# A change to a kernel

A Trainium2 kernel in raw Bass. Each change is traced through the code before it is run; then its result is given, and at the end why.

## The inputs

From the reference program:

~~~python
D_MODEL = 1024
BATCH = 1
SEQ = 256
DEPTH = 2
HEAD_DIM = 64
ROPE_THETA = 500000.0
ROPE_FRAC = 4
EPS = 1e-6
Q_BLOCK = 128
A_WIDTH = D_MODEL // 2
A_GROUPS = 4
A_GDIM = A_WIDTH // A_GROUPS
A_CHUNK = 128
B_HEADS = 8
B_QK_DIM = 32
B_V_DIM = 2 * B_QK_DIM
B_WIDTH = B_HEADS * B_V_DIM
C_WIDTH = D_MODEL // 2
C_KERNEL = 31
D_HEADS = 8
D_KV_GROUPS = 2
D_WIDTH = D_HEADS * HEAD_DIM
CMP_BLOCK = 32
CMP_STRIDE = 16
CMP_HIDDEN = 2 * HEAD_DIM
SLC_BLOCK = 64
SLC_TOPK = 16
WINDOW = 512
MEM_TOKENS = 256
M_HEADS = 4
M_WIDTH = M_HEADS * HEAD_DIM
MIX_WIDTH = A_WIDTH + B_WIDTH + M_WIDTH
EVEN_SPLITS = (A_WIDTH, A_WIDTH, A_WIDTH,
               2 * B_HEADS * B_QK_DIM, 2 * B_HEADS * B_QK_DIM, B_WIDTH, B_WIDTH,
               M_WIDTH, M_WIDTH)
ODD_SPLITS = (C_WIDTH, C_WIDTH, C_WIDTH,
              D_WIDTH, 6 * D_KV_GROUPS * HEAD_DIM, 3 * D_HEADS, D_WIDTH,
              M_WIDTH, M_WIDTH)
EVEN_IN = sum(EVEN_SPLITS)
ODD_IN = sum(ODD_SPLITS)
DEPTH_2 = 1
def setup_inputs(seed=0):
    out = dict(first_inputs(seed))
    for name, value in second_inputs(seed + 1).items():
        if name != "x":
            out[name + "_2"] = value
    return out
def setup_inputs(seed=0):
    import zlib
    import numpy as np
    out = dict(_drawn_inputs(seed))
    spreads = {}
    factors = {'mem_norm': 8.0,
     'l0_a_vnorm': 5.371,
     'l0_b_qnorm': 3.176,
     'l0_b_knorm': 3.023,
     'l0_b_lk1': 3.407,
     'l0_b_lq2': 200.0,
     'l0_b_subln': 3.843,
     'l0_m_qnorm': 8.0,
     'l0_m_knorm': 8.0,
     'l1_c_conv_b': 4.896,
     'l1_c_norm': 3.642,
     'l1_d_qnorm': 8.0,
     'l1_d_knorm': 8.0,
     'l1_d_cmp_pos_k': 21.539,
     'l1_d_cmp_pos_v': 31.072,
     'l1_m_qnorm': 8.0,
     'l1_m_knorm': 8.0,
     'norm1_w_2': 4.024,
     'merge_gate_b_2': 8.0,
     'ret_gn_w_2': 21.809,
     'lru_conv_b_2': 20.762,
     'lru_b_r_2': 49.715,
     'lru_b_i_2': 41.483,
     'norm2_w_2': 13.13,
     'ffn_conv_b_2': 19.313,
     'norm_f_w_2': 22.813}
    for name, (base, spread) in spreads.items():
        noise = np.random.default_rng([zlib.crc32(name.encode()), seed]).standard_normal(out[name].shape)
        drawn = base * np.exp(spread * noise) if base else spread * noise
        out[name] = __import__('jax').numpy.asarray(drawn.astype(out[name].dtype))
    for name, factor in factors.items():
        out[name] = (out[name] * factor).astype(out[name].dtype)
    return out
~~~

## The kernel

This version passes the check below. Parts that the changes do not touch are left out, as marked.

~~~python
from contextlib import ExitStack
import numpy as np
import concourse.bass as bass
from concourse import mybir
F32 = mybir.dt.float32
F32R = mybir.dt.float32r
I32 = mybir.dt.int32
ALU = mybir.AluOpType
ACT = mybir.ActivationFunctionType
AX_X = mybir.AxisListType.X
P = 128
S = 256
T = S // P
D = 1024
KT = D // P
CH = 512
HC = CH // 2
# ... lines 18 to 22 left out
WHOLE_SLOTS = 2 * SPLIT_SLOTS - 1
LEAD = 2
# ... lines 25 to 32 left out
N_CMP = 15
# ... lines 34 to 47 left out
    for name, width in spec:
# ... lines 49 to 51 left out
L0_FILL = ["a_v", "a_u", "a_g", "b_g"]
L1_FILL = ["c_b", "c_a", "c_g", "d_g"]
# ... lines 54 to 65 left out
class Ring:
    def __init__(self, full, free, names):
        self.full, self.free, self.names = full, free, names
        self.index = {n: i for i, n in enumerate(names)}
        self.after = {}
        assert len(self.index) == len(names)
    def slot(self, name):
        return self.index[name] % len(self.full)
    def claim(self, eng, name):
        turn = self.index[name] // len(self.full)
        if turn > 0:
            eng.wait_ge(self.free[self.slot(name)], turn)
    def arrived(self, eng, name):
        eng.wait_ge(self.full[self.slot(name)], self.index[name] // len(self.full) + 1)
    def read(self, eng, name):
        eng.wait_ge(self.free[self.slot(name)], self.index[name] // len(self.full) + 1)
    def filled(self, ins, name):
        ins.then_inc(self.full[self.slot(name)], 1)
    def freed(self, ins, name, eng):
        ins.then_inc(self.free[self.slot(name)], 1)
        self.read(eng, name)
class Milestones:
    def __init__(self, sem, names):
        self.sem, self.names, self.done = sem, names, 0
    def mark(self, ins, name, eng):
        assert self.names[self.done] == name, (self.names[self.done], name)
        self.done += 1
        ins.then_inc(self.sem, 1)
        eng.wait_ge(self.sem, self.done)
    def wait(self, eng, name):
        eng.wait_ge(self.sem, self.names.index(name) + 1)
class Chain:
    def __init__(self, eng, sem):
        self.eng, self.sem, self.count = eng, sem, 0
# ... lines 100 to 102 left out
        self.eng.wait_ge(self.sem, self.count)
class Unit:
    def __init__(self, kind, head, sub=0):
# ... lines 106 to 112 stand in the diff
            self.keys, self.blocks = (P, S), [(0, 0), (1, 0), (1, 1)]
        else:
            self.keys, self.blocks = (S, S), [(0, 0), (0, 1), (1, 0), (1, 1)]
        self.width = sum(self.keys)
    def seg(self, t):
        return slice(self.keys[0] * t, self.keys[0] * t + self.keys[t])
    def cols(self, t, kb):
# ... lines 120 to 126 stand in the diff
def pieces_at(i, n):
    before = fill_after(i - 1, n) // KT if i else 0
# ... lines 129 to 152 left out
def build(nc, early_d, late_d, positions_d, x_d, mem_d, blocks_d, out_d):
# ... lines 154 to 158 left out
    with ExitStack() as ctx:
        def sb(name, shape, dt=F32):
            return ctx.enter_context(nc.sbuf_tensor(name, shape, dt))
        def sem(name):
            return ctx.enter_context(nc.semaphore(name))
        x = sb("x", [P, T, D])
        h_rows = sb("h_rows", [P, T, D])
        rows = sb("rows", [P, T, 4096])
# ... lines 167 to 178 left out
        mkv = attention[:, 0:2048].rearrange("p (l t n) -> p l t n", l=2, t=T)
        mk_t = attention[:, 2048:3072].rearrange("p (l a s) -> p l a s", l=2, a=2)
        mq_t = attention[:, 3072:3584].rearrange("p (a s) -> p a s", a=2)
# ... lines 182 to 189 left out
        q_t = sb("q_t", [P, 4, S])
        k_t = sb("k_t", [P, 4, S])
        logits = sb("logits", [P, 3, 512])
        gate_tmp = logits[:, 2, :].rearrange("p (t n) -> p t n", t=T)
        probs_t = sb("probs_t", [P, 2, 512])
        scratch = sb("scratch", [P, 1024])
        rope_tmp = sb("rope_tmp", [P, 4, P])
        sumsq = sb("sumsq", [P, 64])
        x_sums = sb("x_sums", [P, 6, T])
        coef = sb("coef", [P, T])
# ... lines 200 to 207 stand in the diff
        gates = sb("gates", [P, T, 24])
        conv_in = [rows[:, f // 2, (f % 2) * (S + 30):(f % 2 + 1) * (S + 30)] for f in range(4)]
# ... lines 210 to 212 left out
        hid = sb("hid", [P, 2, 2 * N_CMP])
        kvc = sb("kvc", [P, 2, 2, 64])
        kc_rows = logits[:, 1, 0:256].rearrange("p (g c d) -> p g c d", g=2, d=64)
# ... lines 216 to 228 stand in the diff
            return rows[:, i // 2, c0 + 512 * (i % 2):c0 + 512 * (i % 2 + 1)]
        ident = E("ident")
        ws_masked = E("a_ws_t")
        loaded = {n: sem(f"{n}_loaded") for n in ("early", "mem", "x", "positions", "late")}
# ... lines 233 to 239 left out
        src_full = Milestones(sem("src_full"), ["cmp", "xc", "lru_y"] + [f"mix{i}" for i in range(4)]
                              + [f"ffn{j}" for j in range(2 * FFN_STEPS)])
# ... lines 242 to 258 stand in the diff
        NORMS = [("mem", 2), ("x0", 2), ("mk0", 8), ("q", 32), ("k", 32), ("mq0", 8), ("a_v", 8),
                 ("y_b", 16), ("x1", 2), ("dq", 16), ("mk1", 8), ("dk", 8), ("kc", 2), ("mq1", 8), ("y_c", 2), ("x2", 2), ("gn0", 4), ("gn1", 4),
                 ("x3", 2), ("final", 2)]
        mean_ready = Milestones(sem("mean_ready"), [n for n, _ in NORMS])
        rstd_ready = Milestones(sem("rstd_ready"), [n for n, _ in NORMS])
        squares = Milestones(sem("squares"), ["mem", "x0", "x1", "x2", "x3", "final"])
        lam_dots = sem("lam_dots")
        lam_exp = sem("lam_exp")
        gate_m = Milestones(sem("gate_m"), [0, 1])
        fill_act = Milestones(sem("fill_act"), [(0, k, p) for p in range(8) for k in (("square", "tanh") if p < 4 else ("tanh",))] +
                              [(1, "tanh", p) for p in range(4, 8)])
        fill_poly = Milestones(sem("fill_poly"), [(0, p) for p in range(4)])
        ws_ready = sem("ws_ready")
        rest_done = sem("rest_done")
        x_ready = Milestones(sem("x_ready"), ["x1", "x2", "x3", "final"])
        gates_tanh = sem("gates_tanh")
        hid_tanh = Milestones(sem("hid_tanh"), ["k", "v"])
# ... lines 276 to 305 left out
        def slot_left(eng, part):
            if part > 0:
                last = max(j for j in whole_done if j % WHOLE_SLOTS == part - 1)
                eng.wait_ge(*whole_done[last])
# ... lines 310 to 320 left out
        pv_after = {}
# ... lines 322 to 327 left out
        def _(pe):
# ... lines 329 to 337 left out
            def ends(half, sem_, value):
# ... lines 339 to 344 left out
            def fill(ring, mm, name):
                ring.filled(mm, name)
                ring.after[name] = level()
# ... lines 348 to 401 left out
            def out_rest(layer):
# ... lines 403 to 406 left out
                for c in range(4):
                    ring, bank = out_ring(c)
                    use = (f"out{layer}", c)
                    ring.claim(pe, use)
                    for t in range(T):
                        for k in range(2):
                            mm = products(psum[:, bank + ring.slot(use), t * HC:(t + 1) * HC],
# ... lines 414 to 416 left out
                mm.then_inc(rest_done, 1)
                ends(half, rest_done, layer + 1)
            def out_project(layer, early_k, turn_others):
                late_k = [k for k in range(KT) if k not in early_k]
                def add(c, ks):
                    ring, bank = out_ring(c)
                    use = (f"out{layer}", c)
                    w = half_view(use)
                    for t in range(T):
                        for k in ks:
                            mm = products(psum[:, bank + ring.slot(use), t * HC:(t + 1) * HC],
# ... lines 428 to 437 left out
                add(0, late_k)
                add(1, late_k)
# ... lines 440 to 467 stand in the diff
            normed.wait(pe, "mem")
            for j in range(4):
                turn_pair(f"mem{j}", lambda a, t: rows[:, t, (2 * j + a) * P:(2 * j + a + 1) * P])
# ... lines 471 to 488 left out
            normed.wait(pe, "mq0")
# ... lines 490 to 493 left out
            chunk_read(pe, "kv0")
            def operands0(u):
# ... lines 496 to 527 stand in the diff
                xpose.claim(pe, f"z{t}")
                for g in range(4):
                    mm = nc.tensor.matmul(psum[:, XPOSE_BANK + xpose.slot(f"z{t}"), g * P:(g + 1) * P],
# ... lines 531 to 555 left out
            normed.wait(pe, "dq")
# ... lines 557 to 559 left out
            src_full.wait(pe, "cmp")
# ... lines 561 to 582 left out
            for c in range(2):
                mm = nc.tensor.transpose(psum[:, XPOSE_BANK + xpose.slot("hid_t"), c * 2 * N_CMP:(c + 1) * 2 * N_CMP],
# ... lines 585 to 588 left out
            for c in range(2):
                for g in range(2):
                    at = (2 * c + g) * 64
                    mm = nc.tensor.matmul(psum[0:N_CMP, XPOSE_BANK + xpose.slot("kvc"), at:at + 64],
# ... lines 593 to 597 left out
            for g in range(2):
                mm = nc.tensor.transpose(psum[:, XPOSE_BANK + xpose.slot("kc"), g * 16:(g + 1) * 16],
                                         kc_rows[0:16, g].rearrange("p a d -> p (a d)"), ident[0:16, 0:16])
            fill(xpose, mm, "kc")
            normed.wait(pe, "mq1")
# ... lines 603 to 605 left out
            chunk_read(pe, "dkv2")
            def operands1(u):
# ... lines 608 to 621 stand in the diff
                for f in range(4):
                    mm = nc.tensor.transpose(psum[:, XPOSE_BANK + xpose.slot(f"yc{t}"), f * P:(f + 1) * P],
# ... lines 624 to 719 left out
            def ffn_down(i):
                for h in range(2):
# ... lines 722 to 731 left out
                    mm.then_inc(down_done, 1)
# ... lines 733 to 740 left out
        def _(sp):
            sp.dma_start(rows[:, :, 0:D], mem_d.rearrange("(t p) d -> p t d", p=P)).then_inc(loaded["mem"], 16)
# ... lines 743 to 760 left out
        def _(act):
            link = Chain(act, act_chain)
            split = [0]
            def split_to(n):
                while split[0] < min(n, len(HALVES)):
                    j = split[0]
                    if j >= SPLIT_SLOTS:
                        act.wait_ge(*half_done[j - SPLIT_SLOTS])
                    else:
                        slot_left(act, 2 * j)
                    for q in (2 * j, 2 * j + 1):
                        act.wait_ge(quarter_landed[q % RAW_SLOTS], 16 * (q // RAW_SLOTS + 1))
                        nc.scalar.activation(split_part(w_hi, q), raw[:, q % RAW_SLOTS, :],
                                             ACT.Copy).then_inc(w_hi_ready, 1)
                    split[0] += 1
            def arrive(ring, name):
                split_to(ring.after[name] + LEAD)
                ring.arrived(act, name)
            def settle(ring, name):
                split_to(ring.after[name] + LEAD)
                ring.read(act, name)
            def bank_of(use):
                return psum[:, PROJ_BANK + proj.slot(use), :]
            def source_hi(name, dst, gain):
# ... lines 785 to 788 left out
                else:
                    for a in range(2):
                        ins = nc.scalar.activation(dst[:, a, :], bank[:, a * S:(a + 1) * S], ACT.Copy,
                                                   scale=gain[:, a:a + 1])
                src_hi.mark(ins, name, act)
            def source(name, dst, gain):
                arrive(xpose, name)
                bank = psum[:, XPOSE_BANK + xpose.slot(name), :]
                if isinstance(gain, float):
                    ins = nc.scalar.activation(dst, bank.rearrange("p (a s) -> p a s", a=2), ACT.Copy, scale=gain)
                else:
                    for a in range(2):
                        ins = nc.scalar.activation(dst[:, a, :], bank[:, a * S:(a + 1) * S], ACT.Copy,
                                                   scale=gain[:, a:a + 1])
# ... lines 803 to 812 left out
            def square_sums(name, src):
                for t in range(T):
                    ins = nc.scalar.activation(act_tmp[:, :, :].rearrange("p a n -> p (a n)"), src[:, t, 0:D], ACT.Square,
                                               accum_out=x_sums[:, squares.done, t:t + 1])
# ... lines 817 to 819 left out
            def copy_chunk(name, dst, cols=(HC, HC)):
                for half in range(2):
                    arrive(proj, (name, half))
                    c = slice(half * HC, half * HC + cols[half])
                    proj.freed(nc.scalar.activation(
                        dst[:, :, c], bank_of((name, half)).rearrange("p (t n) -> p t n", t=T)[:, :, 0:cols[half]],
                        ACT.Copy), (name, half), act)
            def unit_exp(i, u):
# ... lines 828 to 839 stand in the diff
                    split_to(pv_after[i - 2] + LEAD)
# ... lines 841 to 849 stand in the diff
            square_sums("x0", x)
            act.wait_ge(loaded["early"], 16)
            even_sources("mem", mem_t[0], E("mem_norm"))
# ... lines 853 to 859 left out
            nc.scalar.activation(lam_tmp[:, 2:4], lam_tmp[:, 0:2], ACT.Exp).then_inc(lam_exp, 1)
# ... lines 861 to 866 left out
            def fill_half(layer, p, name, gelu):
# ... lines 868 to 879 left out
                else:
                    fill_act.mark(nc.scalar.activation(act_tmp[:, p % 2, :], src, ACT.Tanh, scale=0.5),
                                  (layer, "tanh", p), act)
            def fill_tanh(layer, p):
# ... lines 884 to 890 stand in the diff
                        unit_exp(base + i, units[i])
                        for p in pieces_at(i, n):
                            gelu = layer == 0 and p < 4
                            fill_half(layer, p, (fill[p // 2], p % 2), gelu)
                            if gelu:
# ... lines 896 to 911 stand in the diff
            x_ready.wait(act, "x1")
            square_sums("x1", x)
# ... lines 914 to 918 left out
            nc.scalar.activation(gates[:, :, :], rows[:, :, 1280:1304], ACT.Tanh, scale=0.5).then_inc(gates_tanh, 1)
            act.wait_ge(gates_tanh, 1)
            for j, name in enumerate("kv"):
                arrive(xpose, f"hid_{name}")
                hid_tanh.mark(nc.scalar.activation(act_tmp[0:2 * N_CMP, j, 0:P],
                                                   psum[0:2 * N_CMP, XPOSE_BANK + xpose.slot(f"hid_{name}"), 0:P],
# ... lines 925 to 933 stand in the diff
            nc.scalar.activation(act_tmp[:, :, :], rows[:, :, 3584:4096], ACT.Tanh, scale=0.5).then_inc(yc_tanh, 1)
            act.wait_ge(yc_tanh, 1)
# ... lines 936 to 949 left out
            nc.scalar.activation(lam_exp_in[:, :], lam_exp_in[:, :], ACT.Exp).then_inc(lam_neg_exp, 1)
# ... lines 951 to 982 left out
            nc.scalar.activation(rows[:, :, 3072:4096], rows[:, :, 3072:4096], ACT.Sqrt, scale=0.25).then_inc(lru_root, 1)
# ... lines 984 to 993 left out
            for b in range(2):
                for half in range(2):
# ... lines 996 to 1000 left out
                    nc.scalar.activation(act_tmp[:, n % 2, :], bank_of(use), ACT.Tanh, scale=0.5).then_inc(g_tanh, 1)
# ... lines 1002 to 1024 left out
            for i in range(FFN_STEPS):
                for half in range(2):
# ... lines 1027 to 1029 left out
                    nc.scalar.activation(part, part, ACT.Gelu_apprx_tanh).then_inc(conv_gelu, 1)
# ... lines 1031 to 1040 left out
        def _(vec):
# ... lines 1042 to 1044 left out
            def split_to(n):
                split[0] = max(split[0], min(n, len(HALVES)))
            def arrive(ring, name):
                split_to(ring.after[name] + LEAD)
                ring.arrived(vec, name)
            def settle(ring, name):
                split_to(ring.after[name] + LEAD)
                ring.read(vec, name)
# ... lines 1053 to 1086 left out
            def spread(ap, shape, axis):
                return ap.unsqueeze(axis).broadcast_to(shape)
            def scale_from(name, sums, count, factor=1.0):
                n = mean_ready.names.index(name)
                width = NORMS[n][1]
# ... lines 1092 to 1109 left out
            def rope(src, cos, sin, half, tmp=None):
                p, a, g, d = src.shape
                shape = [p, a, g, half]
# ... lines 1113 to 1118 left out
                V.tensor_tensor(tmp[2], x1, s_, ALU.mult)
                link(V.tensor_tensor(tmp[3], x2, c, ALU.mult))
                link(V.tensor_tensor(x1, tmp[0], tmp[1], ALU.subtract))
# ... lines 1122 to 1134 stand in the diff
                r = scale_from(name, x_sums[:, squares.names.index(name), :], D)
                for t in range(T):
# ... lines 1137 to 1162 left out
            V.tensor_tensor(ws[0], ws[1], spread(E("tril_t"), [P, 4, P], 1), ALU.mult).then_inc(ws_ready, 1)
# ... lines 1164 to 1180 left out
            for j, (name, c0, gain, dst) in enumerate((("q", 1536, "b_qnorm", q_t), ("k", 2048, "b_knorm", k_t))):
                chunk_settled("b_" + name)
                v = heads(rows, c0, 16, 32)
# ... lines 1184 to 1228 stand in the diff
                if gelu:
                    fill_act.wait(vec, (layer, "square", p))
                    link(V.tensor_scalar(tmp, tmp, GELU_A, 1.0, ALU.mult, ALU.add))
# ... lines 1232 to 1244 stand in the diff
                    extra(i)
            FILL0_COL = {"a_v": 512, "a_u": 0, "a_g": 1024, "b_g": 3072}
            def piece0(p):
                name, t = L0_FILL[p // 2], p % 2
                fill_piece(0, p, (name, t), rows[:, :, FILL0_COL[name] + HC * t:FILL0_COL[name] + HC * (t + 1)], p < 4)
                if p == 1:
                    chunk_settled("a_v")
                    normed.mark(grouped_norm("a_v", heads(rows, 512, 4, P),
                                             E("a_vnorm").rearrange("p (g d) -> p g d", d=P), 0.5), "a_v", vec)
# ... lines 1254 to 1263 stand in the diff
                arrive(xpose, f"z{t}")
                for g in range(4):
# ... lines 1266 to 1268 left out
                xpose.freed(ins, f"z{t}", vec)
            for t in range(T):
# ... lines 1271 to 1277 stand in the diff
                        "y_b", vec)
            source("yb0_1", y_whole[0][:, 6:8, :], 0.5 * (1.0 - LAM_INIT))
            def residual(layer):
                for c in range(4):
                    ring, bank = out_ring(c)
                    use = (f"out{layer}", c)
                    arrive(ring, use)
                    part = x[:, :, c * HC:(c + 1) * HC]
# ... lines 1286 to 1294 left out
            dq = heads(rows, 0, 8, 64)
# ... lines 1296 to 1299 left out
            bank = psum[:, XPOSE_BANK + xpose.slot("cmp"), :]
            for g in range(2):
                for jh in range(2):
                    at = g * S + 16 * jh
                    ins = V.tensor_tensor(cmp_blocks[:, jh, g], bank[:, at:at + 240].rearrange("p (n j) -> p n j", j=16),
                                          spread(E("cmp_pos")[:, 16 * jh:16 * jh + 16], [P, N_CMP, 16], 1), ALU.add)
# ... lines 1306 to 1312 stand in the diff
            link(rope(dk, E("cos1"), E("sin1"), 8))
            for t in range(T):
                pair = rows[:, t, 3072:3584].rearrange("p (g c d) -> p g c d", c=2, d=64)
# ... lines 1316 to 1323 left out
            first = gates[:, :, 0:24:3]
# ... lines 1325 to 1350 left out
            xpose.freed(V.tensor_copy(kc_t[:, :, :].rearrange("p g n -> p (g n)"),
                                      psum[:, XPOSE_BANK + xpose.slot("kc"), 0:32]), "kc", vec)
# ... lines 1353 to 1359 stand in the diff
                    return
                if name == "c_a":
# ... lines 1362 to 1383 left out
            conv = conv_steps()
            def extra1(i):
# ... lines 1386 to 1394 stand in the diff
            for f in range(4):
                ins = V.tensor_scalar(conv_out[:, f, :], conv_out[:, f, :], 0.5, E("conv_b")[:, f:f + 1],
                                      ALU.mult, ALU.add)
            normed.mark(ins, "conv", vec)
            for t in range(T):
                arrive(xpose, f"yc{t}")
                xpose.freed(V.tensor_copy(rows[:, t, 3584:4096], psum[:, XPOSE_BANK + xpose.slot(f"yc{t}"), :]),
# ... lines 1402 to 1409 stand in the diff
            yc = heads(rows, 3584, 1, 512)
            grouped_norm("y_c", yc, E("c_norm")).then_inc(yc_normed, 1)
# ... lines 1412 to 1611 left out
        def _(pool):
            link = Chain(pool, pool_chain)
            split = [0]
            def split_to(n):
                while split[0] < min(n, len(HALVES)):
                    j = split[0]
                    for q in (2 * j, 2 * j + 1):
                        pool.wait_ge(w_hi_ready, q + 1)
                        if j < SPLIT_SLOTS:
                            slot_left(pool, 2 * j + 1)
                        lo, full, hi = split_part(w_lo, q), raw[:, q % RAW_SLOTS, :], split_part(w_hi, q)
                        for c in range(0, QUARTER, LO_COLS):
                            at = slice(c, c + LO_COLS)
                            ins = nc.gpsimd.tensor_tensor(lo[:, at], full[:, at], hi[:, at].bitcast(F32), ALU.subtract)
                        ins.then_inc(w_lo_ready, 1)
                    split[0] += 1
            link(nc.gpsimd.memset(minus_half[:, :], -0.5))
            def conv_steps():
                products_ = rope_tmp[:, :, :].rearrange("p (b a) s -> p b (a s)", b=2)
                for tap in range(31):
# ... lines 1632 to 1636 left out
                    elif tap == 30:
                        nc.gpsimd.tensor_tensor(dst, dst, part, ALU.add).then_inc(conv_sums, 1)
# ... lines 1639 to 1670 left out
    ends = 16 * np.arange(N_CMP) + 31
# ... lines 1672 to 1766 left out
~~~

## The check

Each version is built for the chip and then run in the instruction-level simulator with its race detector on. The run must end, and the outputs must be finite and agree with the reference within bounds. A version can fail by a data race, a semaphore race, a deadlock, NaN or inf, wrong values, a read of memory that it has not written, or a refusal by the build. The simulator fills memory that was never written with NaN and refuses most reads of bytes that still belong to an earlier tile.

## Change 1, to the kernel above

~~~diff
--- before.py
+++ after.py
@@ -106,7 +106,6 @@
         self.kind, self.head, self.sub = kind, head, sub
         self.causal = kind in ("diff", "slc", "win")
         self.k_rows = 32 if kind == "diff" else 64
-        self.scale = float(self.k_rows) ** -0.5
         if kind == "cmp":
             self.keys, self.blocks = (16, 16), [(0, 0), (1, 0)]
         elif self.causal:
@@ -120,7 +119,8 @@
         at = self.keys[0] * t + P * kb
         return slice(at, at + min(P, self.keys[t]))
 UNITS0 = [Unit("mem", h) for h in range(4)] + [Unit("diff", h, m) for h in range(8) for m in range(2)]
-UNITS1 = [Unit("mem", h) for h in range(4)] + [Unit(k, h) for h in range(8) for k in ("cmp", "slc", "win")]
+UNITS1 = [Unit("mem", h) for h in range(4)] + [Unit(k, h + j) for h in range(0, 8, 2) for k in ("cmp", "slc", "win")
+                                               for j in range(2)]
 FILL_MM = 4 * T * KT
 def fill_after(i, n):
     return min(FILL_MM, FILL_MM * (i + 1) // n)
@@ -200,8 +200,8 @@
         mean_sq = sb("mean_sq", [P, 2, 64])
         rstd = sb("rstd", [P, 2, 64])
         minus_half = sb("minus_half", [P, 64])
-        neg_max = sb("neg_max", [P, 2, T])
-        row_sum = sb("row_sum", [P, 2, T])
+        neg_max = sb("neg_max", [P, 4, T])
+        row_sum = sb("row_sum", [P, 4, T])
         row_inv = sb("row_inv", [P, T])
         row_scale = sb("row_scale", [P, T])
         lam_tmp = sb("lam_tmp", [P, 8])
@@ -216,13 +216,15 @@
         kc_t = sb("kc_t", [P, 2, 16])
         act_tmp = sb("act_tmp", [P, 2, 512])
         psum = ctx.enter_context(nc.psum_tensor("psum", [P, 8, 512], F32))
-        PROJ_BANK, SCORE_BANK, XPOSE_BANK, OUT_BANK = 0, 2, 4, 6
+        PROJ_BANK, SCORE_BANK, XPOSE_BANK = 0, 2, 5
         def E(name, rows_=P):
             at, width = e_at[name]
             return early[0:rows_, at:at + width]
         def L(name):
             at, width = l_at[name]
             return late[:, at:at + width]
+        def out_tile(i):
+            return psum[:, XPOSE_BANK + xpose.slot(("unit", i)), 0:T * 64].rearrange("p (t d) -> p t d", t=T)
         def tile_of(c0, f):
             return rows[:, f // 4, c0 + S * (f % 4):c0 + S * (f % 4 + 1)]
         def pair_of(c0, i):
@@ -242,17 +244,15 @@
         src_lo = Milestones(sem("src_lo"), src_full.names[1:])
         src_hi = Milestones(sem("src_hi"), SRC)
         proj = Ring([sem(f"proj_full{i}") for i in range(2)], [sem(f"proj_free{i}") for i in range(2)], proj_names())
-        xpose = Ring([sem(f"xpose_full{i}") for i in range(2)], [sem(f"xpose_free{i}") for i in range(2)],
+        xpose = Ring([sem(f"xpose_full{i}") for i in range(3)], [sem(f"xpose_free{i}") for i in range(3)],
                      xpose_names())
         n_units = len(UNITS0) + len(UNITS1)
-        score = Ring([sem(f"score_full{i}") for i in range(2)], [sem(f"score_free{i}") for i in range(2)],
+        score = Ring([sem(f"score_full{i}") for i in range(3)], [sem(f"score_free{i}") for i in range(3)],
                      list(range(len(UNITS0))) + [("out0", 2), ("out0", 3)] + list(range(len(UNITS0), n_units))
                      + [("out1", 2), ("out1", 3)] + list(range(n_units, n_units + RET_HEADS)))
         logits_ready = sem("logits_ready")
-        exp_done = sem("exp_done")
-        probs_ready = sem("probs_ready")
+        probs_in = sem("probs_in")
         pv_done = sem("pv_done")
-        heads_out = Milestones(sem("heads_out"), ["mem0", "diff", "mem1", "nsa"])
         normed = Milestones(sem("normed"), ["mem", "x0", "mk0", "q", "k", "mq0", "a_v", "y_m0", "y_a0", "y_b",
                                                "x1", "dq", "mk1", "dk", "hid", "kc", "mq1", "conv", "y_m1",
                                                "y_d", "y_c", "x2", "rq", "rk", "g_ret", "x3"])
@@ -440,28 +440,30 @@
                 for c in range(2, 4):
                     begin((f"out{layer}", c))
                     add(c, [*early_k, *late_k])
-            def unit_scores(i, u, q, k):
-                score.claim(pe, i)
+            def pair_scores(i, pair, operands):
+                for j in range(2):
+                    score.claim(pe, i + j)
                 for t in range(T):
-                    mm = nc.tensor.matmul(psum[:, SCORE_BANK + score.slot(i), u.seg(t)],
-                                          q[:, t * P:(t + 1) * P], k[:, 0:u.keys[t]], start=True, stop=True)
-                fill(score, mm, i)
+                    for j, u in enumerate(pair):
+                        q, k = operands(u)[0:2]
+                        mm = nc.tensor.matmul(psum[:, SCORE_BANK + score.slot(i + j), u.seg(t)],
+                                              q[:, t * P:(t + 1) * P], k[:, 0:u.keys[t]], start=True, stop=True)
+                        if t == T - 1:
+                            fill(score, mm, i + j)
             def unit_turn(i, u):
-                pe.wait_ge(probs_ready, i + 1)
+                score.read(pe, i)
                 xpose.claim(pe, ("unit", i))
                 bank = psum[:, XPOSE_BANK + xpose.slot(("unit", i)), :]
                 for n, (t, kb) in enumerate(u.blocks):
                     rows_ = u.cols(t, kb).stop - u.cols(t, kb).start
                     mm = nc.tensor.transpose(bank[0:rows_, n * P:(n + 1) * P], logits[:, i % 3, u.cols(t, kb)], ident)
                 fill(xpose, mm, ("unit", i))
-            def unit_values(i, u, v, col, first, last):
-                xpose.read(pe, ("unit", i))
+            def unit_values(i, u, v):
+                pe.wait_ge(probs_in, i + 1)
                 for n, (t, kb) in enumerate(u.blocks):
                     ends = n + 1 == len(u.blocks) or u.blocks[n + 1][0] != t
-                    mm = nc.tensor.matmul(psum[:, OUT_BANK + t, col:col + 64],
-                                          probs_t[0:v(kb).shape[0], i % 2, n * P:(n + 1) * P],
-                                          v(kb), start=(first and kb == 0), stop=(last and ends),
-                                          skip_group_check=True)
+                    mm = nc.tensor.matmul(out_tile(i)[:, t, :], probs_t[0:v(kb).shape[0], i % 2, n * P:(n + 1) * P],
+                                          v(kb), start=kb == 0, stop=ends, skip_group_check=True)
                 mm.then_inc(pv_done, 1)
                 pv_after[i] = level()
             pe.wait_ge(loaded["early"], 16)
@@ -496,32 +498,29 @@
                 if u.kind == "mem":
                     r, j = 64 * (u.head % 2), u.head // 2
                     return (mq_t[r:r + 64, j, :], mk_t[r:r + 64, 0, j, :],
-                            lambda kb: mkv[:, 0, kb, 256 + 64 * u.head:320 + 64 * u.head], 64 * u.head, True, True)
+                            lambda kb: mkv[:, 0, kb, 256 + 64 * u.head:320 + 64 * u.head])
                 r, j = 32 * ((2 * u.head + u.sub) % 4), u.head // 2
                 return (q_t[r:r + 32, j, :], k_t[r:r + 32, j, :],
-                        lambda kb: rows[:, kb, 2560 + 64 * u.head:2624 + 64 * u.head], 64 * u.head,
-                        u.sub == 0, u.sub == 1)
-            def layer_units(units, base, operands, fill, group_starts):
+                        lambda kb: rows[:, kb, 2560 + 64 * u.head:2624 + 64 * u.head])
+            def layer_units(units, base, operands, fill):
                 filler = (s for name in fill for t in range(T)
                           for s in (features_piece if name in ("c_a", "c_b") else rows_piece)(name, t, h_whole))
                 n = len(units)
                 issued = 0
-                unit_scores(base, units[0], *operands(units[0])[0:2])
+                pair_scores(base, units[0:2], operands)
                 for i in range(n + 2):
-                    if i + 1 < n:
-                        unit_scores(base + i + 1, units[i + 1], *operands(units[i + 1])[0:2])
                     while issued < fill_after(i, n):
                         next(filler, None)
                         issued += 1
                     if 1 <= i <= n:
                         unit_turn(base + i - 1, units[i - 1])
+                    if i % 2 == 1 and i + 1 < n:
+                        pair_scores(base + i + 1, units[i + 1:i + 3], operands)
                     if i >= 2:
-                        if i - 2 in group_starts:
-                            heads_out.wait(pe, group_starts[i - 2])
-                        unit_values(base + i - 2, units[i - 2], *operands(units[i - 2])[2:])
+                        unit_values(base + i - 2, units[i - 2], operands(units[i - 2])[2])
                 for _ in filler:
                     pass
-            layer_units(UNITS0, 0, operands0, L0_FILL, {4: "mem0"})
+            layer_units(UNITS0, 0, operands0, L0_FILL)
             pe.wait_ge(ws_ready, 1)
             normed.wait(pe, "a_v")
             for t in range(T):
@@ -608,14 +607,14 @@
                 r, g = 64 * (u.head % 2), u.head // 4
                 if u.kind == "mem":
                     return (mq_t[r:r + 64, u.head // 2, :], mk_t[r:r + 64, 1, u.head // 2, :],
-                            lambda kb: mkv[:, 1, kb, 256 + 64 * u.head:320 + 64 * u.head], 64 * u.head, True, True)
+                            lambda kb: mkv[:, 1, kb, 256 + 64 * u.head:320 + 64 * u.head])
                 if u.kind == "cmp":
                     k, v = kc_t[r:r + 64, g, :], lambda kb: kvc[0:16, 1, g, :]
                 else:
                     j = 2 * (u.kind == "win") + g
                     k, v = k_t[r:r + 64, j, :], lambda kb: rows[:, kb, 1024 + 64 * j:1024 + 64 * (j + 1)]
-                return q_t[r:r + 64, u.head // 2, :], k, v, 64 * u.head, u.kind == "cmp", u.kind == "win"
-            layer_units(UNITS1, len(UNITS0), operands1, L1_FILL, {0: "diff", 4: "mem1"})
+                return q_t[r:r + 64, u.head // 2, :], k, v
+            layer_units(UNITS1, len(UNITS0), operands1, L1_FILL)
             normed.wait(pe, "conv")
             for t in range(T):
                 xpose.claim(pe, f"yc{t}")
@@ -828,12 +827,11 @@
                 split_to(score.after[i] + LEAD - 1)
                 act.wait_ge(logits_ready, i + 1)
                 for t in range(T):
-                    ins = nc.scalar.activation(logits[:, i % 3, u.seg(t)], logits[:, i % 3, u.seg(t)], ACT.Exp,
-                                               bias=neg_max[:, i % 2, t:t + 1], scale=-1.0,
-                                               accum_out=row_sum[:, i % 2, t:t + 1])
-                ins.then_inc(exp_done, 1)
+                    ins = nc.scalar.activation(logits[:, i % 3, u.seg(t)], psum[:, SCORE_BANK + score.slot(i), u.seg(t)],
+                                               ACT.Exp, bias=neg_max[:, i % 4, t:t + 1], scale=-1.0,
+                                               accum_out=row_sum[:, i % 4, t:t + 1])
+                score.freed(ins, i, act)
                 split_to(score.after[i] + LEAD)
-                act.wait_ge(exp_done, i + 1)
             def unit_evac(i, u):
                 arrive(xpose, ("unit", i))
                 if i >= 2:
@@ -841,9 +839,8 @@
                     act.wait_ge(pv_done, i - 1)
                 n = len(u.blocks) * P
                 keys = min(P, u.keys[0])
-                xpose.freed(nc.scalar.activation(probs_t[0:keys, i % 2, 0:n],
-                                                 psum[0:keys, XPOSE_BANK + xpose.slot(("unit", i)), 0:n], ACT.Copy),
-                            ("unit", i), act)
+                nc.scalar.activation(probs_t[0:keys, i % 2, 0:n], psum[0:keys, XPOSE_BANK + xpose.slot(("unit", i)), 0:n],
+                                     ACT.Copy).then_inc(probs_in, 1)
             act.wait_ge(loaded["mem"], 16)
             square_sums("mem", rows)
             act.wait_ge(loaded["x"], 16)
@@ -884,7 +881,7 @@
                 fill_poly.wait(act, (layer, p))
                 fill_act.mark(nc.scalar.activation(act_tmp[:, p % 2, :], act_tmp[:, p % 2, :], ACT.Tanh, scale=GELU_C),
                               (layer, "tanh", p), act)
-            def layer_units(layer, units, base, fill, groups):
+            def layer_units(layer, units, base, fill):
                 n = len(units)
                 for i in range(n + 2):
                     if i < n:
@@ -896,16 +893,7 @@
                                 fill_tanh(layer, p)
                     if 1 <= i <= n:
                         unit_evac(base + i - 1, units[i - 1])
-                    for last, name, dst, width in groups:
-                        if i == last + 2:
-                            split_to(pv_after[base + last] + LEAD)
-                            act.wait_ge(pv_done, base + last + 1)
-                            for t in range(T):
-                                ins = nc.scalar.activation(dst(t), psum[:, OUT_BANK + t, 0:width], ACT.Copy)
-                            heads_out.mark(ins, name, act)
-            layer_units(0, UNITS0, 0, L0_FILL,
-                        [(3, "mem0", lambda t: rows[:, t, 3584:3840], 256),
-                         (19, "diff", lambda t: rows[:, t, 1536:2048], 512)])
+            layer_units(0, UNITS0, 0, L0_FILL)
             source("ym0", h_whole[0][:, 0:2, :], 0.5)
             source("ya0_0", y_whole[0][:, 0:2, :], 0.25)
             source("yb0_0", y_whole[0][:, 4:6, :], 0.5 * (1.0 - LAM_INIT))
@@ -925,9 +913,7 @@
                                                    ACT.Tanh, scale=0.5), name, act)
             copy_chunk("m_qg1", rows[:, :, 1536:2048])
             gate_m.mark(nc.scalar.activation(gate_tmp[:, :, :], rows[:, :, 1792:2048], ACT.Tanh, scale=0.5), 1, act)
-            layer_units(1, UNITS1, len(UNITS0), L1_FILL,
-                        [(3, "mem1", lambda t: rows[:, t, 1536:1792], 256),
-                         (27, "nsa", lambda t: rows[:, t, 3072:3584], 512)])
+            layer_units(1, UNITS1, len(UNITS0), L1_FILL)
             source("ym1", h_whole[0][:, 0:2, :], 0.5)
             source("yb1_0", y_whole[0][:, 4:6, :], 0.5)
             act.wait_ge(yc_normed, 1)
@@ -1122,13 +1108,13 @@
                 return V.tensor_tensor(x2, tmp[2], tmp[3], ALU.add)
             def heads(base, c0, g, d):
                 return base[:, :, c0:c0 + g * d].rearrange("p t (g d) -> p t g d", d=d)
-            def turn_in(name, dst, gain=None):
+            def turn_in(name, dst, factor=None):
                 arrive(xpose, name)
                 src = psum[:, XPOSE_BANK + xpose.slot(name), :].rearrange("p (a s) -> p a s", a=2)
-                if gain is None:
+                if factor is None:
                     ins = V.tensor_copy(dst, src)
                 else:
-                    ins = V.tensor_tensor(dst, src, spread(gain, [P, 2, S], 2), ALU.mult)
+                    ins = V.tensor_scalar(dst, src, factor, None, ALU.mult)
                 xpose.freed(ins, name, vec)
             def norm_rows(name, src, dst):
                 squares.wait(vec, name)
@@ -1184,45 +1170,45 @@
                 link(grouped_norm(name, v, E(gain)))
                 normed.mark(rope(v, E("cos0"), E("sin0"), 4), name, vec)
                 for j in range(2):
-                    turn_in(f"{name}{j}", dst[:, 2 * j:2 * j + 2, :])
+                    turn_in(f"{name}{j}", dst[:, 2 * j:2 * j + 2, :], -32 ** -0.5 if name == "q" else None)
             chunk_settled("m_qg0")
             normed.mark(grouped_norm("mq0", heads(rows, 3584, 4, 64), E("m0_qnorm")), "mq0", vec)
             gate_m.wait(vec, 0)
             link(V.scalar_tensor_tensor(rows[:, :, 3840:4096], gate_tmp[:, :, :], 1.0, rows[:, :, 3840:4096],
                                         ALU.add, ALU.mult))
-            turn_in("mq0", mq_t[:, :, :])
-            def unit_logits(i, u):
+            turn_in("mq0", mq_t[:, :, :], -64 ** -0.5)
+            def unit_max(i, u):
                 arrive(score, i)
-                if i >= 3:
-                    arrive(xpose, ("unit", i - 3))
-                src = psum[:, SCORE_BANK + score.slot(i), 0:u.width]
-                e = logits[:, i % 3, 0:u.width]
-                if u.kind == "mem":
-                    ins = V.tensor_scalar(e, src, -u.scale, None, ALU.mult)
-                else:
-                    mask = E("cmp_mask") if u.kind == "cmp" else E("causal")
-                    ins = V.scalar_tensor_tensor(e, src, -u.scale, mask, ALU.mult, ALU.add)
-                score.freed(ins, i, vec)
-                settle(score, i)
+                bank = psum[:, SCORE_BANK + score.slot(i), :]
+                if u.kind == "cmp":
+                    link(V.tensor_tensor(bank[:, 0:u.width], bank[:, 0:u.width], E("cmp_mask"), ALU.add))
+                elif u.causal:
+                    corners = [v.rearrange("p (b k) -> p b k", k=P)[:, 0:3:2, :] for v in (bank[:, 0:3 * P], E("causal"))]
+                    link(V.tensor_tensor(corners[0], corners[0], corners[1], ALU.add))
                 if u.keys[0] == u.keys[1]:
-                    ins = V.tensor_reduce(neg_max[:, i % 2, :], e.rearrange("p (t k) -> p t k", t=T), AX_X, ALU.min)
+                    ins = V.tensor_reduce(neg_max[:, i % 4, :], bank[:, 0:u.width].rearrange("p (t k) -> p t k", t=T),
+                                          AX_X, ALU.min)
                 else:
                     for t in range(T):
-                        ins = V.tensor_reduce(neg_max[:, i % 2, t:t + 1], logits[:, i % 3, u.seg(t)], AX_X, ALU.min)
+                        ins = V.tensor_reduce(neg_max[:, i % 4, t:t + 1], bank[:, u.seg(t)], AX_X, ALU.min)
                 ins.then_inc(logits_ready, 1)
                 vec.wait_ge(logits_ready, i + 1)
-            def unit_probs(i, u, factor):
-                vec.wait_ge(exp_done, i + 1)
+            def unit_out(i, u, dst, factor, first):
+                score.read(vec, i)
                 w = row_inv
-                link(V.reciprocal(row_inv[:, :], row_sum[:, i % 2, :]))
+                link(V.reciprocal(row_inv[:, :], row_sum[:, i % 4, :]))
                 if factor is not None:
                     link(V.tensor_tensor(row_scale[:, :], row_inv[:, :], factor, ALU.mult))
                     w = row_scale
-                for t in range(T):
-                    e = logits[:, i % 3, u.seg(t)]
-                    ins = V.tensor_scalar(e, e, w[:, t:t + 1], None, ALU.mult)
-                ins.then_inc(probs_ready, 1)
-                vec.wait_ge(probs_ready, i + 1)
+                vec.wait_ge(pv_done, i + 1)
+                part = dst[:, :, 64 * u.head:64 * (u.head + 1)]
+                if first:
+                    ins = V.tensor_tensor(part, out_tile(i), spread(w[:, :], [P, T, 64], 2), ALU.mult)
+                else:
+                    for t in range(T):
+                        ins = V.scalar_tensor_tensor(part[:, t], out_tile(i)[:, t, :], w[:, t:t + 1], part[:, t],
+                                                     ALU.mult, ALU.add)
+                xpose.freed(ins, ("unit", i), vec)
             def fill_piece(layer, p, name, dst, gelu):
                 src = by_tokens(bank_of(name))
                 tmp = by_tokens(act_tmp[:, p % 2, :])
@@ -1232,13 +1218,13 @@
                     fill_poly.mark(V.tensor_tensor(tmp, tmp, src, ALU.mult), (layer, p), vec)
                 fill_act.wait(vec, (layer, "tanh", p))
                 proj.freed(V.scalar_tensor_tensor(dst, tmp, 1.0, src, ALU.add, ALU.mult), name, vec)
-            def layer_units(layer, units, base, fill, factor, piece, extra):
+            def layer_units(layer, units, base, place, piece, extra):
                 n = len(units)
-                for i in range(n + 2):
+                for i in range(n + 3):
                     if i < n:
-                        unit_logits(base + i, units[i])
-                    if 1 <= i <= n:
-                        unit_probs(base + i - 1, units[i - 1], factor(units[i - 1]))
+                        unit_max(base + i, units[i])
+                    if i >= 3:
+                        unit_out(base + i - 3, units[i - 3], *place(units[i - 3]))
                     if i < n:
                         for p in pieces_at(i, n):
                             piece(p)
@@ -1254,10 +1240,11 @@
                 if p == 5:
                     chunk_settled("a_g")
                     link(V.tensor_tensor(rows[:, :, 0:512], rows[:, :, 0:512], rows[:, :, 1024:1536], ALU.mult))
-            layer_units(0, UNITS0, 0, L0_FILL, lambda u: coef[:, :] if (u.kind, u.sub) == ("diff", 1) else None,
-                        piece0, lambda i: None)
-            split_to(pv_after[len(UNITS0) - 1] + LEAD)
-            heads_out.wait(vec, "mem0")
+            def place0(u):
+                if u.kind == "mem":
+                    return rows[:, :, 3584:3840], None, True
+                return rows[:, :, 1536:2048], coef[:, :] if u.sub == 1 else None, u.sub == 0
+            layer_units(0, UNITS0, 0, place0, piece0, lambda i: None)
             normed_ym = V.tensor_tensor(rows[:, :, 3840:4096], rows[:, :, 3584:3840], rows[:, :, 3840:4096], ALU.mult)
             normed.mark(normed_ym, "y_m0", vec)
             for t in range(T):
@@ -1271,7 +1258,6 @@
                 settle(xpose, f"z{t}")
             normed.mark(V.memset(lam_tmp[:, 7:8], 0.0), "y_a0", vec)
             source("ya0_1", y_whole[0][:, 2:4, :], 0.25)
-            heads_out.wait(vec, "diff")
             o = heads(rows, 1536, 8, 64)
             link(grouped_norm("y_b", o, E("b_subln")))
             normed.mark(V.tensor_tensor(rows[:, :, 3072:3584], rows[:, :, 3072:3584], rows[:, :, 1536:2048], ALU.mult),
@@ -1306,7 +1292,7 @@
             xpose.freed(ins, "cmp", vec)
             src_full.mark(V.memset(lam_tmp[:, 7:8], 0.0), "cmp", vec)
             for j in range(2):
-                turn_in(f"dq{j}", q_t[:, 2 * j:2 * j + 2, :])
+                turn_in(f"dq{j}", q_t[:, 2 * j:2 * j + 2, :], -64 ** -0.5)
             memory_keys(1)
             dk = heads(rows, 768, 4, 64)
             link(grouped_norm("dk", dk, E("d_knorm")))
@@ -1353,7 +1339,7 @@
             gate_m.wait(vec, 1)
             link(V.scalar_tensor_tensor(rows[:, :, 1792:2048], gate_tmp[:, :, :], 1.0, rows[:, :, 1792:2048],
                                         ALU.add, ALU.mult))
-            turn_in("mq1", mq_t[:, :, :])
+            turn_in("mq1", mq_t[:, :, :], -64 ** -0.5)
             def piece1(p):
                 name, t = L1_FILL[p // 2], p % 2
                 if name == "c_b":
@@ -1386,9 +1372,12 @@
                 if i >= CONV_FROM:
                     for _ in range(2 * len(CONV_VECTOR)):
                         next(conv, None)
-            layer_units(1, UNITS1, len(UNITS0), L1_FILL,
-                        lambda u: None if u.kind == "mem" else
-                        gates[:, :, 3 * u.head + ("cmp", "slc", "win").index(u.kind)], piece1, extra1)
+            def place1(u):
+                if u.kind == "mem":
+                    return rows[:, :, 1536:1792], None, True
+                kind = ("cmp", "slc", "win").index(u.kind)
+                return rows[:, :, 3072:3584], gates[:, :, 3 * u.head + kind], kind == 0
+            layer_units(1, UNITS1, len(UNITS0), place1, piece1, extra1)
             for _ in conv:
                 pass
             vec.wait_ge(conv_sums, 1)
@@ -1402,8 +1391,6 @@
                             f"yc{t}", vec)
             normed.mark(V.tensor_tensor(rows[:, :, 1792:2048], rows[:, :, 1536:1792], rows[:, :, 1792:2048], ALU.mult),
                         "y_m1", vec)
-            split_to(pv_after[n_units - 1] + LEAD)
-            heads_out.wait(vec, "nsa")
             normed.mark(V.tensor_tensor(rows[:, :, 2560:3072], rows[:, :, 2560:3072], rows[:, :, 3072:3584], ALU.mult),
                         "y_d", vec)
             source("yb1_1", y_whole[0][:, 6:8, :], 0.5)
~~~

### Trace

1. The hunks, in order.
- `Unit.scale` is removed. `UNITS1` is reordered into head pairs: cmp h, cmp h+1, slc h, slc h+1, win h, win h+1.
- `neg_max` and `row_sum` grow to 4 slots.
- Banks: proj 0-1, score 2-4, xpose 5-7. `OUT_BANK` goes and `out_tile(i)` is columns 0:128 of unit i's xpose bank.
- Both rings get 3 slots. `probs_in` replaces `exp_done`, `probs_ready` and `heads_out`.
- PE: `pair_scores` is new. `unit_turn` waits on `score.read`. `unit_values` waits on `probs_in` and writes `out_tile`. The loop is reordered.
- ACT: Exp reads the score bank and frees it. `unit_evac` increments `probs_in` and no longer frees xpose. The group copies are removed.
- DVE: `turn_in` scales q. `unit_max` masks in PSUM. `unit_out` normalises into `rows` and frees xpose. The loop runs n+3 trips.

2. PE schedule, layer 0 (n=20). The prologue scores units 0 and 1 (slots 0 and 1, banks 2 and 3).
- i=1: turn 0, scores 2 and 3.
- i=2: turn 1, values 0.
- i=3: turn 2, scores 4 and 5, values 1.
- i=17: scores 18 and 19. The last values, of unit 19, come at i=21.

Does a claim block for ever? Unit 3 has slot 0, turn 1, and needs exp 0, which `score.read(pe, 0)` has just awaited. At i=3, unit 4 needs exp 1 and unit 5 needs exp 2, both awaited by turns 1 and 2. The claims are met.

Layer 1 has index = i+2, and read and claim use the same index. Units 20 and 21 (slots 1 and 2) claim behind unit 19 and ("out0",2), freed by exp 19 and `residual`. `out_ring` is left out.

3. Cross-engine cycles.
- `unit_turn(j)` claims the bank of unit j-3, freed by `unit_out(j-3)` in DVE trip j. That needs `pv_done >= j-2`, from values j-3 in PE trip j-1, before turn j in trip j+1.
- DVE trip j starts with `unit_max(j)`. For even j, the scores come in PE trip j-1 after turn j-2, which needs `unit_out(j-5)` from DVE trip j-2.
- ACT trip i runs exp i and then evac i-1. Evac i-1 needs turn i-1 (PE trip i) and `pv_done >= i-2` (values i-3, PE trip i-1).
- Values i-2 in PE trip i need evac i-2, from ACT trip i-1.
- PE filler in trip i needs proj banks freed by pieces of earlier trips.

Every wait points backwards, so no cycle forms among these. `xpose_names` is left out.

4. Score bank accesses.
- DVE waits `arrive(score, i)`, adds the mask through `link` and reduces, and the last reduce increments `logits_ready`.
- ACT waits `logits_ready >= i+1` and reads the bank. `score.freed` hands it to the PE claim.
- In `pair_scores` unit i is filled at t=1, j=0. The next matmul goes to another bank, so the DVE read meets no PE write there.
- The two diff units of a pair use different row tiles. The Trainium skill, "PSUM — Partial Sum Buffer", says different row tiles may not write one bank at once. Here slots i and i+1 are distinct banks, and both matmuls into one bank share a row tile.
- The mask add has one PSUM tensor input and an fp32 PSUM output, which that page allows.

5. `logits[:, i % 3]`. The wait `arrive(xpose, ("unit", i - 3))` is gone, so can exp i overwrite what turn i-3 still reads? ACT trip i-2 ran `unit_evac(i-3)`, whose `arrive(xpose, ("unit", i-3))` waits for those transposes. That closes it.
- `gate_tmp` is `logits[:, 2]`. DVE reads it under `link` before `unit_max`, and `logits_ready` carries the order to the exp of the layer's first units.
- `kc_rows` in slot 1 is read by PE transposes whose fill DVE presumably awaits before the copy into `kc_t`. That wait is left out.

6. `neg_max` and `row_sum`.
- `unit_max(i)` overwrites the slot that exp i-4 read. DVE trip i-1 ran `unit_out(i-4)` with `score.read(vec, i-4)`.
- Exp i writes `row_sum[i%4]`, read by the reciprocal of unit i-4 in DVE trip i-1. That reciprocal is linked and precedes `unit_max(i)`, so `logits_ready` orders it.
- With 3 slots this would clash, and with 4 it does not.
- `row_inv` is rewritten only after `xpose.freed` has waited on its reader.

7. The xpose bank in one unit's life: transposes, then ACT copy, then PV matmuls, then DVE read.
- `pe.wait_ge(probs_in, i + 1)` holds the PV write until the copy completes. One increment per unit, all from ACT, gives an unambiguous count.
- `vec.wait_ge(pv_done, i + 1)` precedes the DVE read, and the free precedes the next claim.
- `probs_t[i % 2]` keeps its `pv_done >= i-1` guard.
- ACT no longer waits on its own copy, and its next write to that slot sits behind `pv_done`, which follows `probs_in`.

8. Accumulation. The causal blocks are (0,0) start, (1,0) start and (1,1) add. For mem they are (0,0) start, (0,1) add, (1,0) start and (1,1) add. The t=1 start clears the bank's bits only after the t=0 group has ended, and it clears bits rather than data. The Trainium skill, "TensorE: Matmul & The Clock Gate", states that matmuls start and end in program order. The sums in columns 0:64 and 64:128 hold.

9. Values.
- Before the change e = -scale·s + mask, and now the scale is in q: `-32 ** -0.5` parses as -(32^-0.5), which matches `k_rows` 32. dq and mq use 64.
- The causal width is 128+256 = 384, three blocks. `0:3:2` picks columns 0:128 and 256:384, the diagonal blocks. Block 1 (queries 128-255, keys 0-127) is wholly visible and needs no mask. The window of 512 exceeds S.
- Normalising after PV equals normalising before, since w is per query row, the partition of `out_tile`. For cmp rows w still comes from the same `row_sum` and gate.
- `first` writes each head before the adds: sub 0 before sub 1, and cmp before slc and win in the new order.

10. Earlier writes into `rows`.
- 1536:2048 held q, and 3584:3840 held mq. Their PE transposes were awaited in `turn_in` on DVE. The same holds for 1536:1792 after `turn_in("mq1")`.
- 3072:3584 in layer 1 held the duplicated `pair` keys. The units read `k_t` instead, filled in left-out lines before the scores. Values sit at 1024:1280.
- Layer 0 fills write 0:1536 and 3072:3584, apart from the destinations.
- The removed `heads_out` waits on DVE guarded ACT writes, which are now DVE writes ended by `xpose.freed` with its wait.

11. Weighing. No printed line shows a cycle, an unordered access or a wrong value. The riskiest new access is the PV matmul into the bank ACT has just read, closed by `pe.wait_ge(probs_in, i + 1)`. Next is exp i over `logits[i % 3]`, closed by the arrive in `unit_evac`. Doubt remains in the unseen `out_ring`, the retention section's use of banks, and the `split_to` levels. The forecast is a pass.

Verdict before the run: it passes the check (chance of passing: 66 in 100).

### Result

The version passed the check. It also gave the right result on a Trainium2 chip.

## Why change 1 passed

A near version failed with a data race:

~~~text
PsumBankConflict: PSUM bank conflict (core 0): DVE READ(psum) and the earlier PE WRITE(psum) both use PSUM bank 7, partitions 0-31, and nothing orders them: the earlier instruction is PE instruction #271 and engine DVE is only synchronized with PE instructions through #254.
Prior Instruction I-388 :  PE Matmult out=[dt.float32@psum_set+3776:[[4096, 128], [1, 64]]] in=[dt.float32@attention_set+320:[[3584, 128], [1, 64]], dt.float32@probs_t_set+768:[[1024, 128], [1, 128]]] start_tensor_calc=True stop_tensor_calc=False tile_size=(128, 128) tile_position=(0, 0) 
[cut]
~~~

From that version to this one (the hunks that bear on the fault; one other is left out):

~~~diff
--- before.py
+++ after.py
@@ -217,5 +217,5 @@
         act_tmp = sb("act_tmp", [P, 2, 512])
         psum = ctx.enter_context(nc.psum_tensor("psum", [P, 8, 512], F32))
-        PROJ_BANK, SCORE_BANK, XPOSE_BANK, OUT_BANK = 0, 2, 5, 7
+        PROJ_BANK, SCORE_BANK, XPOSE_BANK = 0, 2, 5
         def E(name, rows_=P):
             at, width = e_at[name]
@@ -225,5 +225,5 @@
             return late[:, at:at + width]
         def out_tile(i):
-            return psum[:, OUT_BANK, 128 * (i % 4):128 * (i % 4 + 1)].rearrange("p (t d) -> p t d", t=T)
+            return psum[:, XPOSE_BANK + xpose.slot(("unit", i)), 0:T * 64].rearrange("p (t d) -> p t d", t=T)
         def tile_of(c0, f):
             return rows[:, f // 4, c0 + S * (f % 4):c0 + S * (f % 4 + 1)]
@@ -245,5 +245,5 @@
         src_hi = Milestones(sem("src_hi"), SRC)
         proj = Ring([sem(f"proj_full{i}") for i in range(2)], [sem(f"proj_free{i}") for i in range(2)], proj_names())
-        xpose = Ring([sem(f"xpose_full{i}") for i in range(2)], [sem(f"xpose_free{i}") for i in range(2)],
+        xpose = Ring([sem(f"xpose_full{i}") for i in range(3)], [sem(f"xpose_free{i}") for i in range(3)],
                      xpose_names())
         n_units = len(UNITS0) + len(UNITS1)
@@ -459,7 +460,5 @@
                 fill(xpose, mm, ("unit", i))
             def unit_values(i, u, v):
-                xpose.read(pe, ("unit", i))
-                if i >= 4:
-                    pe.wait_ge(pv_taken, i - 3)
+                pe.wait_ge(probs_in, i + 1)
                 for n, (t, kb) in enumerate(u.blocks):
                     ends = n + 1 == len(u.blocks) or u.blocks[n + 1][0] != t
@@ -841,7 +840,6 @@
                 n = len(u.blocks) * P
                 keys = min(P, u.keys[0])
-                xpose.freed(nc.scalar.activation(probs_t[0:keys, i % 2, 0:n],
-                                                 psum[0:keys, XPOSE_BANK + xpose.slot(("unit", i)), 0:n], ACT.Copy),
-                            ("unit", i), act)
+                nc.scalar.activation(probs_t[0:keys, i % 2, 0:n], psum[0:keys, XPOSE_BANK + xpose.slot(("unit", i)), 0:n],
+                                     ACT.Copy).then_inc(probs_in, 1)
             act.wait_ge(loaded["mem"], 16)
             square_sums("mem", rows)
@@ -1211,6 +1209,5 @@
                         ins = V.scalar_tensor_tensor(part[:, t], out_tile(i)[:, t, :], w[:, t:t + 1], part[:, t],
                                                      ALU.mult, ALU.add)
-                ins.then_inc(pv_taken, 1)
-                vec.wait_ge(pv_taken, i + 1)
+                xpose.freed(ins, ("unit", i), vec)
             def fill_piece(layer, p, name, dst, gelu):
                 src = by_tokens(bank_of(name))
~~~

The weakest place is the PV output. In `unit_out(i)` DVE reads `out_tile(i)` while PE is free to run `unit_values` of other units. The deciding rule is in the Trainium skill, "PSUM — Partial Sum Buffer": two engines in one bank and quadrant at once collide even on disjoint columns.

The near version kept four 128-column slots in `OUT_BANK` 7. Its wait `pe.wait_ge(pv_taken, i - 3)` protected only the columns being reused. In the message, I-388 writes at offset 3776 = 7·512 + 192: slot 1, t=1. Its `attention` operand at 320 = 256 + 64·1 fits mem head 1, unit 1. The DVE reader is cut off. In the printed lines only `unit_out` reads bank 7 on DVE, and only `unit_out(0)`, whose wait on the PV matmuls is `pv_done >= 1`, is not ordered after unit 1's matmuls. By that page such an overlap would also collide on a chip (not run).

Here `out_tile(i)` lies in the unit's own bank, `XPOSE_BANK + xpose.slot(("unit", i))`, so neighbouring units use different banks of 5 to 7. Within one bank the order is a chain: `arrive(xpose, ("unit", i))` before the ACT copy, `pe.wait_ge(probs_in, i + 1)` before the PV matmuls, `vec.wait_ge(pv_done, i + 1)` before the DVE read, and `xpose.freed(ins, ("unit", i), vec)` before the next `xpose.claim`. In the original kernel `heads_out` kept PE out of the output banks during the ACT copies.

The trace in hindsight. Step 7 decided it by following one xpose bank from transposes to the DVE free. It did not state that separate banks keep `unit_values(i+1)` away from `unit_out(i)`, the collision that the near version shows.

Step 8 lists the flags of causal and mem units correctly and leaves out cmp units, whose two blocks both start.

Steps 2, 3, 5 and 10 rested on left-out lines: `out_ring`, `xpose_names`, the wait on `kc`, the filling of `k_t`. The pass and the right result on a chip settle those, the retention banks and the `split_to` levels for these runs.

To carry over. When matmul outputs move in PSUM in a raw Bass kernel, check for each engine read which other matmuls can write the same bank at that time, not only the same columns, and find the wait or the separate bank that keeps them apart.
